# A change to a kernel

A Trainium2 kernel in raw Bass. Each change is traced through the code before it is run; then its result is given, and at the end why.

## The inputs

From the reference program:

~~~python
D_MODEL = 1024
BATCH = 1
SEQ = 256
DEPTH = 1
GRID_W = 64
CTX_LEN = 256
HEAD_DIM = 64
A_HEADS = 4
R_HEADS = 4
R_DK = 64
R_DV = 128
A_QK = A_HEADS * 2 * HEAD_DIM
A_V = A_HEADS * 2 * HEAD_DIM
R_QK = R_HEADS * R_DK
R_V = R_HEADS * R_DV
D_IN = 2 * A_QK + A_V + 2 * R_QK + 2 * R_V
D_MIX = A_V + R_V
Q_BLOCK = 128
RET_CHUNK = 128
ROPE_BASE = 10000.0
N_EXPERTS = 64
N_GROUPS = 8
TOPK_GROUPS = 4
TOP_K = 8
D_EXPERT = D_MODEL // 4
D_SHARED = D_MODEL // 4
ROUTED_SCALE = 2.5
MOE_BLOCK = 128
NORM_EPS = 1e-6
DEPTH_2 = 2
CHUNK = 64
N_EVEN = (DEPTH_2 + 1) // 2
N_ODD = DEPTH_2 // 2
DEEPNORM_ALPHA = (2.0 * DEPTH_2) ** 0.25
DEEPNORM_BETA = (8.0 * DEPTH_2) ** -0.25
D_FF = 2816
N_SUB = 3
LN_EPS = 1e-5
RMS_EPS = 1e-6
NEG_INF = -1e30
A_HEADS_2 = 8
A_HEAD_DIM = 64
A_WIDTH = A_HEADS_2 * A_HEAD_DIM
IDX_HEADS = 8
IDX_DIM = 64
TOPK_MAX = 256
SPARSE_Q_BLOCK = 32
B_HEADS = 4
B_HEAD_DIM = 128
B_WIDTH = B_HEADS * B_HEAD_DIM
CONV_K = 4
EVEN_IN = sum(EVEN_SIZES)
C_HEADS = 16
def setup_inputs(seed=0):
    out = dict(first_inputs(seed))
    for name, value in second_inputs(seed + 1).items():
        if name != "x":
            out[name + "_2"] = value
    return out
def setup_inputs(seed=0):
    import zlib
    import numpy as np
    out = dict(_drawn_inputs(seed))
    spreads = {}
    factors = {'lambda_k1': 8.0,
     'lambda_q2': 8.0,
     'mod_b_2': 3.779,
     'gdn_a_log_2': 8.0,
     'gdn_dt_bias_2': 2.959,
     'gdn_norm_g_2': 8.0,
     'mla_q_norm_g_2': 8.0,
     'mla_kv_norm_g_2': 8.0}
    for name, (base, spread) in spreads.items():
        noise = np.random.default_rng([zlib.crc32(name.encode()), seed]).standard_normal(out[name].shape)
        drawn = base * np.exp(spread * noise) if base else spread * noise
        out[name] = __import__('jax').numpy.asarray(drawn.astype(out[name].dtype))
    for name, factor in factors.items():
        out[name] = (out[name] * factor).astype(out[name].dtype)
    return out
~~~

## The kernel

This version passes the check below. Parts that the changes do not touch are left out, as marked.

~~~python
import math
from contextlib import ExitStack
import numpy as np
import concourse.bass as bass
from concourse import mybir
P = 128
D = 1024
KT = D // P
T = 256
TT = T // P
HALF = 256
N_EXP = 64
# ... lines 13 to 22 left out
C_QK = 96
# ... lines 24 to 36 left out
CAP = 64
N_BASE = N_EXP // 2
N_OVER = 16
N_PAIRS = N_BASE + N_OVER
N_BLOCKS = 2 * N_OVER
CELLS = 5
IN_FLIGHT = 2
PACED = CELLS
LOOKAHEAD = 4
NOWHERE = 1.0e6
FIRST_MODS = 12
DECAY_AT = (2, 4, 6)
SILU_AT = {10: (0,), 11: (1,), 12: (2, 3), 13: (4, 5)}
def pair_order():
    base, over = iter(range(N_BASE)), iter(range(N_BASE, N_PAIRS))
    kinds = "bbbb" + "obb" * 12 + "ob" * 4
    return [next(base) if k == "b" else next(over) for k in kinds]
def chunk_order():
    out = [0, 1]
    base, over = list(range(2, N_BASE // 2)), list(range(N_BASE // 2, N_PAIRS // 2))
    while base or over:
        out += over[:1] + base[:2]
        over, base = over[1:], base[2:]
    return out
HYB_COLS = [0, 256, 512, 768, 1536, 1792, 1024, 1280, 2120, 2376, 2632, 2888, 3144, 3400, 3664, 3920]
PAIRS = pair_order()
CHUNKS = chunk_order()
PARAMS = {}
_at = 0
for _name, _n in [("norm1_g", 8), ("norm2_g", 8), ("final_g", 8), ("c", 8), ("c_ctx", 8), ("c2", 8),
# ... lines 67 to 72 left out
def shape_constants():
    p = np.arange(P)
    ident = np.eye(P, dtype=np.float32)
    ones = np.ones((P, P), np.float32)
    t = np.arange(T)
    inv = (np.float32(10000.0) ** (-np.arange(16, dtype=np.float32) / np.float32(16))).astype(np.float32)
    d = p % 64
    axis, half, f = d // 32, (d % 32) // 16, d % 16
    pos = np.where(axis[:, None] == 0, (t // 64)[None, :], (t % 64)[None, :]).astype(np.float32)
    ang = (pos * inv[f][:, None]).astype(np.float32).astype(np.float64)
    cos, sin = np.cos(ang).astype(np.float32), np.sin(ang).astype(np.float32)
    swap = np.zeros((P, P), np.float32)
# ... lines 85 to 89 left out
    always = np.concatenate([ident, ones, cos, sin, swap], axis=1)
    i = np.arange(T)[None, :]
    fwd, bwd = [], []
    for kt in range(2):
# ... lines 94 to 96 left out
    for kt in range(2):
# ... lines 98 to 102 left out
    dist = np.concatenate(fwd + bwd, axis=1).astype(np.float32)
    dirs = np.concatenate(mf + mb, axis=1).astype(np.float32)
# ... lines 105 to 110 left out
    chunk = np.concatenate(levels + [ii >= jj, ii > jj], axis=1).astype(np.float32)
    rot = np.zeros((P, C_QK + 1), np.float32)
    for q in range(16):
        rot[64 + 16 + q, 64 + q] = -1.0
        rot[64 + q, 64 + 16 + q] = 1.0
        rot[64 + q, C_QK] = inv[q]
        rot[80 + q, C_QK] = inv[q]
    heads = np.zeros((4, 4 * P), np.float32)
    for h in range(4):
        heads[h, h * P:(h + 1) * P] = 1.0
    tok = np.arange(T)
    before = np.concatenate([(kt * P + p)[:, None] < tok[None, :] for kt in range(2)], axis=1).astype(np.float32)
    wide = lambda row: np.broadcast_to(np.asarray(row, np.float32)[None, :], (P, len(row)))
    own = np.stack([8 * p, 8 * (P + p), p + 1, P + p + 1], axis=1).astype(np.float32)
    rows = np.zeros((P, P), np.float32)
    rows[0:N_EXP] = p[0:N_EXP, None] * P + p[None, :] + 1
    moe = np.concatenate([wide(np.arange(1, CAP + 1)), own, wide(CAP * np.arange(N_BLOCKS)), wide(np.arange(N_BLOCKS)),
                          rows], axis=1).astype(np.float32)
    return {"k_before": before, "k_moe": moe, "k_heads": heads, "k_always": always, "k_dist": dist, "k_dirs": dirs, "k_chunk": chunk, "k_rot": rot}
def build(nc, A, out, h2_rows, moe_rows):
    F32 = mybir.dt.float32
    I32 = mybir.dt.int32
    ALU = mybir.AluOpType
    ACT = mybir.ActivationFunctionType
    AX = mybir.AxisListType.X
    ctx = ExitStack()
    with ctx:
        sems = {}
        def S(name):
            if name not in sems:
                sems[name] = ctx.enter_context(nc.semaphore(name))
            return sems[name]
        def sb(name, shape, dt=F32):
            return ctx.enter_context(nc.sbuf_tensor(name, shape, dt))
        BIG = sb("ring", [P, 17, SLOT])
# ... lines 146 to 153 left out
        GW = sb("expert_weight", [P, 2, T])
        RR = sb("rinv", [P, 2 * T])
        MEAN = sb("mean", [P, T])
        K0 = sb("always", [P, 896])
# ... lines 158 to 167 left out
        IDX = sb("moe_index", [P, N_PAIRS, 2], I32)
        EIDX = sb("moe_expert_rows", [P, N_BLOCKS], I32)
        WS = sb("moe_slot_weight", [P, N_PAIRS])
        PS = ctx.enter_context(nc.psum_tensor("ps", [P, 8, 512], F32))
        IDN, ONES = K0[:, 0:128], K0[:, 128:256]
# ... lines 173 to 193 left out
        uses = {}
        def take(name, bank, full=None, free=None):
# ... lines 196 to 213 left out
        def plan(name, bank, full=None, free=None):
            return settle(take(name, bank, full, free))
# ... lines 216 to 222 left out
        for n in range(8):
            load(A["ada_early"][n], SLOT, ("ada_slot_done", n // 2 + 1))
# ... lines 225 to 233 left out
        for n in range(12):
# ... lines 235 to 240 left out
            load(A["w_in"][n], SLOT, rel)
# ... lines 242 to 264 left out
                load(w[n], SLOT, u.full)
        plan_out("wout", A["w_out"])
        plan("ms_second", 0)
        plan("router", 1, free=("router_sigmoid", 1))
        for n in range(4):
            plan(f"h2t{n}", 3 + n)
        plan("sh_gate", 2, free=("hidden_ready", 1))
        plan("sh_up", 0, free=("hidden_ready", 1))
        plan("rank", 1)
        for n in range(4):
            plan(f"sh_y{n}", 3 + n, full=("units_down", 1))
# ... lines 276 to 281 stand in the diff
            plan(f"mx{i}b", 1)
            plan(f"mg{i}", 2 + i % 2)
# ... lines 284 to 289 stand in the diff
        OVER_AT = [i for i in range(N_PAIRS) if PAIRS[i] >= N_BASE]
        NEED = []
        for i in range(N_PAIRS + 1):
            if i in BASE_AT:
                NEED += [(BASE_AT.index(i), "up_a"), (BASE_AT.index(i), "up_b")]
            if i - 1 in BASE_AT:
                NEED.append((BASE_AT.index(i - 1), "down"))
        CELL = {part: n for n, part in enumerate(NEED)}
        def cell(q, part):
            b = 7 + 2 * ((CELL[q, part] + 1) % CELLS)
            return BIG[:, b:b + 2, :]
        def cell_read(n):
            q, part = NEED[n]
            return uses[f"my{BASE_AT[q]}b" if part == "down" else f"mg{BASE_AT[q]}"].full
        def cell_in(n):
            return (f"cell_in{n % CELLS}", 16 * (n // CELLS + 1))
        def back_in(tt, k):
            return (f"back_in{4 * tt + k // 2}", 16)
        posts_needed = {lp: CHUNKS.index(lp // 2) + 1 for lp in range(N_PAIRS)}
        ph = {}
        unit0 = 1
        ffns = 0
        def plan_units(tag, n, gate, up, down):
            nonlocal unit0, ffns
            q = Use()
            q.n, q.unit0, q.L0, q.sum0, q.down0 = n, unit0, len(loads), ffns * (n - 1 + FAST_CHUNKS), ffns * DOWN_CHUNKS
            q.turn0, q.made0 = 4 * ffns, ffns * (n - 1)
            for e in range(n):
                used = ("hidden_ready", unit0 + e + 1)
                a = 4 * (e % 2)
                if e == 0:
# ... lines 321 to 343 left out
        def plan_ffn(tag, l, s):
            plan_units(tag, FFN_UNITS, A["ffn_gate"][2 * l + s], A["ffn_up"][2 * l + s], A["ffn_down"][2 * l + s])
# ... lines 346 to 372 left out
        for n, kind in enumerate(hyb_slots):
# ... lines 374 to 376 left out
            load(A["hyb_in"][n], SLOT, u.full)
        def plan_attn(tag, heads):
            for h in range(heads):
# ... lines 380 to 418 left out
        plan_out("hout", A["hyb_w_out"])
# ... lines 420 to 425 left out
        for n, w in enumerate([256, 256, 160]):
            u = plan(f"ml{n}", n, free=("latent_copied", n + 1))
            load(A[f"mla_in{n}"], KT * w, u.full)
# ... lines 429 to 435 left out
        for n in range(4):
            load(A["mla_q_up"][n], 3 * 384, uses[f"mq{2 * n + 1}"].full)
# ... lines 438 to 443 left out
        for n in range(2):
            load(A["mla_kv_up"][n], 2 * 1024, uses[f"mv{2 * n + 1}"].full)
        plan_attn("mla", 16)
        plan_out("mout", A["mla_w_out"])
# ... lines 448 to 450 left out
        def wait(eng, pair):
            eng.wait_ge(S(pair[0]), pair[1])
        def slot_view(L, width, kt=KT):
# ... lines 454 to 468 left out
        EB = ar(7168, 4, T)
        SD = AXS.rearrange("p (s k) t -> p s k t", s=2)
        ATTM = HID[:, :, :, :].rearrange("p a b t -> p (a b) t")
        RETM = U_IN[:, 4:8, :]
        MSQ = ar(13568, KT, T)
        SEL4 = ar(17664, 4, P)
        DIST = SQ[:, :, :].rearrange("p (a k) t -> p a k t", a=2)
        ADROW = [buf[0:2, a].rearrange("p b t -> p (b t)") for buf in (SIL, HID) for a in range(2)]
        ROWS = ar(0, 2, 8, D)
        H2T = SQ[:, :, :].rearrange("p (t a) n -> p t (a n)", t=2)
# ... lines 479 to 484 stand in the diff
        SH_UP = BIG[:, 2:4, :].rearrange("p a n -> p (a n)").rearrange("p (k g n) -> p k g n", k=KT, g=2)
        SH_DOWN = BIG[:, 4, :].rearrange("p (k n) -> p k n", k=2)
        C_ROW = AACC[:, :, :].rearrange("p a n -> p (a n)")
        C2_EARLY = SIL[:, :, :, :].rearrange("p a b t -> p (a b t)")
        P1 = MEAN[:, 0:4 * N_PAIRS].rearrange("p (l t b) -> p l t b", t=2, b=2)
        DW = K0[:, 256:256 + 12 * N_PAIRS].rearrange("p (l t b c) -> p l t b c", t=2, b=2, c=3)
        OH = [GW[:, :, :].rearrange("p a t -> p (a t)").rearrange("p (q s) -> p q s", s=CAP),
              BC[:, :].rearrange("p (q s) -> p q s", s=CAP)]
        BEFORE = GW
        C_SLOT, C_ROW0, C_TOK, C_J64, C_J = MC[:, 0:64], MC[:, 64:66], MC[:, 66:68], MC[:, 68:100], MC[:, 100:132]
# ... lines 495 to 497 left out
        TAB = PS[:, 7, 0:6 * N_PAIRS].rearrange("p (l c) -> p l c", c=6)
# ... lines 499 to 532 left out
        VV = ar(10752, 2, D)
# ... lines 534 to 588 left out
        y_of = lambda kt: PS[:, 4 + kt // 2, (kt % 2) * T:(kt % 2 + 1) * T]
        pi32 = float(np.float32(math.pi))
# ... lines 591 to 594 left out
        def _(sp):
            for s in range(2):
                sp.dma_start(XS[:, s].rearrange("p k t -> p (k t)"), A["streams"][s]).then_inc(S("streams_in"), 16)
            sp.dma_start(K0[:, :], A["k_always"][:, :]).then_inc(S("always_in"), 16)
            def fetch(L):
                view, n = loads[L]
                if L >= SLOTS:
                    wait(sp, released[L - SLOTS])
                sp.dma_start(WR[:, L % SLOTS, 0:n], view).then_inc(S(f"weights_in{L % SLOTS}"), 16)
# ... lines 604 to 608 left out
            def shared(name, dst, slots):
                for slot in slots:
                    wait(sp, released[18 + slot])
                sp.dma_start(dst, A[name]).then_inc(S(f"{name}_in"), 16)
            def base(q, part, *free):
                n = CELL[q, part]
                if n >= CELLS:
                    wait(sp, cell_read(n - CELLS))
                for f in free:
                    wait(sp, f)
                if n >= PACED:
                    wait(sp, cell_in(n - IN_FLIGHT))
                if part == "down":
                    src = A["exp_down"][2 * q * P:(2 * q + 2) * P, :].rearrange("(e p) n -> p e n", e=2)
                else:
                    expert = 2 * q + (part == "up_b")
                    src = A["exp_up"][expert * P:(expert + 1) * P, :].rearrange("p (a n) -> p a n", a=2)
                sp.dma_start(cell(q, part), src).then_inc(S(cell_in(n)[0]), 16)
            shared("shared_up", BIG[:, 2:4, :].rearrange("p a n -> p (a n)"), (0, 1))
            base(0, "up_a", uses["do3"].full, ("ret_weights", 4))
            base(0, "up_b", uses["ro3"].full)
            base(1, "up_a", ("mix_ready", 1))
            base(1, "up_b")
            shared("shared_down", BIG[:, 4, :], (2,))
            base(0, "down", released[23])
            for n in range(4):
                wait(sp, uses[f"h2t{n}"].free)
            for tt in range(TT):
                sp.dma_start(h2_rows[tt * P:(tt + 1) * P, :], H2T[:, tt, :]).then_inc(S("h2_stored"), 16)
# ... lines 638 to 655 stand in the diff
            fetch_all(ph["ffn1"].L0, FFN_LOADS)
            fetch_all(ph["ffn2"].L0, FFN_LOADS)
            fetch_all(L_MLA, 3)
            fetch_all(L_QUP, 4)
            fetch_all(L_KVUP, 2)
            fetch_all(out_loads["mout"], 4)
            fetch_all(ph["ffn3"].L0, FFN_LOADS)
            for n in range(4):
                sp.wait_ge(S("result_ready"), 2 * n + 2)
                sp.dma_start(out[:, 2 * n:2 * n + 2, :], X[:, 2 * n:2 * n + 2, :]).then_inc(S("out_stored"), 16)
            sp.wait_ge(S("out_stored"), 16 * 4)
        @block.tensor
        def _(pe):
# ... lines 669 to 671 left out
            def open_bank(name):
                u = uses[name]
                if u.prev is not None:
                    wait(pe, u.prev.free)
                return PS[:, u.bank]
            def full(ins, name):
                ins.then_inc(S(uses[name].full[0]), 1)
# ... lines 679 to 696 left out
            for q in range(16):
                if q % 4 == 0:
                    pe.wait_ge(S("ada_row_copied"), q // 4 + 1)
                last = nc.tensor.transpose(b[:, 2 * q:2 * q + 2], ADROW[q // 4][:, (q % 4) * P:(q % 4 + 1) * P],
                                           IDN[0:2, 0:2])
# ... lines 702 to 744 left out
            def diff_scores(u):
# ... lines 746 to 748 left out
                for m in range(2):
                    b = PS[:, uses[f"ds{u}a"].bank + m]
                    full(mm(b[:, :], DQ[64 * m:64 * m + 64, h, qt * P:(qt + 1) * P], DK[64 * m:64 * m + 64, h, :],
                            start=True, stop=True), f"ds{u}" + "ab"[m])
# ... lines 753 to 759 left out
            def diff_turn(u):
                pe.wait_ge(S("diff_weights"), u + 1)
                b = open_bank(f"dt{u}")
                for kb in range(4):
                    last = nc.tensor.transpose(b[:, kb * P:(kb + 1) * P], PR[:, u % 2, 0, kb * P:(kb + 1) * P], IDN)
                full(last, f"dt{u}")
            def ret_scores(h):
# ... lines 767 to 769 left out
                for m in range(2):
# ... lines 771 to 775 left out
                    full(last, f"rs{h}" + "ab"[m])
# ... lines 777 to 860 left out
            for kt in range(KT):
# ... lines 862 to 864 left out
                for tt in range(TT):
# ... lines 866 to 868 left out
            for n in range(4):
                b = open_bank(f"h2t{n}")
                tt, half = n // 2, n % 2
                for q in range(4):
                    last = nc.tensor.transpose(b[:, q * P:(q + 1) * P], U_IN[:, 4 * half + q, tt * P:(tt + 1) * P], IDN)
# ... lines 874 to 887 left out
            for kt in range(TT):
# ... lines 889 to 898 left out
            def table(k):
                pe.wait_ge(S("onehot"), k + 1)
                for a in range(2):
                    lp = 2 * CHUNKS[k] + a
                    for tt in range(TT):
                        last = mm(TAB[:, lp, :], OH[k % 2][:, 4 * a + 2 * tt:4 * a + 2 * tt + 2, :],
# ... lines 905 to 911 left out
            for q, src in enumerate((ROUTE_G, ROUTE_D)):
                for tt in range(TT):
                    last = nc.tensor.transpose(b[0:N_EXP, q * T + tt * P:q * T + (tt + 1) * P], src[:, tt, :], IDN)
            full(last, "ov_a")
            b = open_bank("ov_b")
            for tt in range(TT):
                nc.tensor.transpose(b[0:N_EXP, tt * P:(tt + 1) * P], ROUTE_W[:, tt, :], IDN)
            for q, src in enumerate((OV_BEG, OV_END)):
                last = nc.tensor.transpose(b[0:N_EXP, T + q * P:T + (q + 1) * P], src, IDN)
            full(last, "ov_b")
            pe.wait_ge(S("routed"), CHOSEN)
            for q in range(3):
                for tt in range(TT):
                    mm(OVP[:, q, tt, :], OV_T[:, q, tt * P:(tt + 1) * P], OV_SEL, start=True, stop=True)
            full(mm(OVE, C_EROW, OV_SEL, start=True, stop=True), "ov_p")
            def gather_in(i):
                bs = [open_bank(f"mx{i}{x}") for x in "ab"]
                pe.wait_ge(S(f"rows_in{i % LOOKAHEAD}"), 16 * (i // LOOKAHEAD + 1))
                for k in range(KT):
                    last = nc.tensor.transpose(bs[k // 4][:, (k % 4) * P:(k % 4 + 1) * P], XG[i % LOOKAHEAD][:, k * P:(k + 1) * P], IDN)
                    if k % 4 == 3:
                        full(last, f"mx{i}{'ab'[k // 4]}")
            def gate_up(i):
                b = open_bank(f"mg{i}")
                for x in "ab":
# ... lines 937 to 952 left out
            def hidden_turn(i):
# ... lines 954 to 956 left out
                for m in range(2):
                    last = nc.tensor.transpose(b[:, m * P:(m + 1) * P], h[:, m, :], IDN)
                full(last, f"mh{i}")
            def down(i):
                bs = [open_bank(f"my{i}{y}") for y in "ab"]
# ... lines 962 to 971 left out
                for y in range(2):
# ... lines 973 to 976 left out
                    full(last, f"my{i}{'ab'[y]}")
            gather_in(0)
            for i in range(N_PAIRS):
                gate_up(i)
                if i:
                    hidden_turn(i - 1)
                if i + 1 < N_PAIRS:
                    gather_in(i + 1)
                if i:
                    down(i - 1)
                for k in (2 + 2 * i, 3 + 2 * i):
                    if k < len(CHUNKS):
                        if k % 2 == 0:
# ... lines 990 to 1007 stand in the diff
            def fast(banks, w, sums, turned, src, k0, half, sums_at, first=True, last=True):
                x, y = (PS[:, b, :] for b in banks)
                at = lambda z, r: z[:, r * P:(r + 1) * P]
                block = lambda i, j: w[:, j * half:(j + 1) * half, i * P:(i + 1) * P]
                tok = lambda j, t: src[:, k0 + j * half:k0 + (j + 1) * half, t * P:(t + 1) * P]
                terms = [(at(x, 0), block(0, 0), tok(0, 0)), (at(y, 0), block(0, 1), tok(1, 0)),
                         (at(y, 2), block(1, 1), turned[:, 3]), (at(x, 1), sums[:, 0], turned[:, 0]),
                         (at(x, 3), sums[:, 1], turned[:, 1]), (at(x, 2), sums[:, 2], turned[:, 2]),
                         (at(y, 1), sums[:, 3], tok(1, 1))]
                for n, (dst, a, b) in enumerate(terms):
# ... lines 1018 to 1023 left out
            def units(tag, phase, norm):
# ... lines 1025 to 1048 left out
                def down(p, c):
# ... lines 1050 to 1065 left out
                    else:
                        for kt in range(DOWN_KT[c]):
                            for m in range(2):
                                ins = mm(y_of(6 + m), w[:, kt, m * P:(m + 1) * P], HIDA[:, k0 + kt, :],
# ... lines 1070 to 1101 left out
            def indexer():
# ... lines 1103 to 1108 left out
                for tt in range(TT):
# ... lines 1110 to 1115 left out
                for n in range(8):
                    r = slice(64 * (n % 2), 64 * (n % 2) + 64)
                    b = open_bank(f"ix{n}")
                    for qt in range(TT):
# ... lines 1120 to 1155 left out
            def scores_of(tag, score):
                def scores(h):
                    b = open_bank(f"{tag}_s{h}")
                    for qt in range(TT):
# ... lines 1160 to 1163 left out
            def attention(tag, heads, scores, value, probs, att, beside=None, begun=False):
                k0 = {"dsa": 0, "mla": 8}[tag]
                def product(h):
# ... lines 1167 to 1170 left out
                    for kb in range(TT):
                        last = mm(o[:, (h % 2) * T:(h % 2 + 1) * T], value(h // 2, kb), att[:, h % 2, kb, :],
                                  start=kb == 0, stop=kb == TT - 1)
# ... lines 1174 to 1180 left out
                for h in range(heads):
                    if h + 2 < heads:
# ... lines 1183 to 1185 left out
                    for kb in range(TT):
                        for qt in range(TT):
                            last = nc.tensor.transpose(b[:, kb * T + qt * P:kb * T + (qt + 1) * P],
                                                       probs[:, h % 2, qt, kb * P:(kb + 1) * P], IDN)
# ... lines 1190 to 1194 left out
                product(heads - 1)
# ... lines 1196 to 1214 left out
            for n in range(2, BZ_AT):
                if n == 6:
                    indexer()
                if n == BZ_AT - 1:
# ... lines 1219 to 1222 left out
                    for tt in range(TT):
                        mm(b[0:4, tt * P:(tt + 1) * P], s_g[:, 4 * tt:4 * tt + 4], incl_, start=True, stop=True)
                    for tt in range(TT):
                        last = nc.tensor.transpose(b[0:4, T + tt * P:T + (tt + 1) * P], s_beta[:, 4 * tt:4 * tt + 4], IDN)
# ... lines 1227 to 1233 left out
            for tt in range(TT):
                last = nc.tensor.transpose(b[:, 4 * tt:4 * tt + 4], GRW[:, tt * P:(tt + 1) * P], IDN[0:4, 0:4])
# ... lines 1236 to 1250 left out
            def values_turned(n):
                b = open_bank(f"gd_v{n}")
                for m in range(4):
                    h, tt = 2 * n + m // 2, m % 2
                    last = nc.tensor.transpose(b[:, m * P:(m + 1) * P], QKV[:, 8 + h, tt * P:(tt + 1) * P], IDN)
                full(last, f"gd_v{n}")
            def keys_turned():
                b = open_bank("gd_k0")
                for h in range(4):
                    last = nc.tensor.transpose(b[:, h * P:(h + 1) * P], QKV[:, 4 + h, 0:P], IDN)
                full(last, "gd_k0")
            for n in range(2):
                pe.wait_ge(S("inv_masked"), n + 1)
                b = open_bank(f"gx0_{n}")
                for m in range(4):
                    last = nc.tensor.transpose(b[:, m * P:(m + 1) * P], GOFF[:, 4 * n + m, :], IDN)
# ... lines 1267 to 1378 left out
            for n in range(2):
# ... lines 1380 to 1390 left out
                for tt in range(TT):
# ... lines 1392 to 1409 left out
        def _(act):
# ... lines 1411 to 1413 left out
            def full(name):
                wait(act, uses[name].full)
                return PS[:, uses[name].bank]
            def freed(ins, name):
                ins.then_inc(S(uses[name].free[0]), 1)
            act.dma_start(COLS[:, :], A["cols"]).then_inc(S("cols_in"), 16)
# ... lines 1420 to 1433 left out
            act.dma_start(SQ[:, :, :].rearrange("p a t -> p (a t)"), A["k_dist"][:, :]).then_inc(S("router_in"), 16)
            act.dma_start(RW[:, :, :].rearrange("p k n -> p (k n)"), A["router"]).then_inc(S("router_in"), 16)
            act.dma_start(BEFORE[:, :, :].rearrange("p a n -> p (a n)"), A["k_before"][:, :]).then_inc(S("router_in"), 16)
            act.dma_start(MC[:, :], A["k_moe"][:, :]).then_inc(S("router_in"), 16)
# ... lines 1438 to 1463 left out
            def diff_exp(u):
# ... lines 1465 to 1467 left out
                for m in range(2):
                    b = full(f"ds{u}" + "ab"[m])
# ... lines 1470 to 1538 left out
            def y_copy(i):
                b = full(f"my{i}a")
                if i == 2:
                    act.wait_ge(S("h2_stored"), 32)
                if i >= 4:
                    act.wait_ge(S(f"y_out{i % 4}"), 16 * (i // 4))
                freed(go(YB[i % 4][:, 0:512], b, ACT.Copy), f"my{i}a")
            xt_copy(0)
            for i in range(N_PAIRS):
                silu(i)
                if i + 1 < N_PAIRS:
# ... lines 1550 to 1552 left out
            y_copy(N_PAIRS - 1)
# ... lines 1554 to 1592 left out
            def exps_of(tag, logits, probs):
                def exps(h):
# ... lines 1595 to 1597 left out
                    for qt in range(TT):
# ... lines 1599 to 1636 left out
            def attention(tag, heads, exps, att, beside=None, begun=False):
# ... lines 1638 to 1646 left out
                for h in range(heads):
# ... lines 1648 to 1654 left out
                    if h + 2 < heads:
# ... lines 1656 to 1660 left out
                pair_out(heads // 2 - 1)
# ... lines 1662 to 1718 left out
            for n in range(2):
# ... lines 1720 to 1724 left out
                for tt in range(TT):
# ... lines 1726 to 1732 left out
        def _(pool):
            def spread(dst, src, name):
                pool.dma_start(dst, src.to_broadcast([P] + list(src.shape[1:]))).then_inc(S(name), 16)
            pool.dma_start(SM[:, 0:80], A["spread_small"]).then_inc(S("spread_in"), 16)
            pool.dma_start(BC[:, 0:256], A["spread_lambda"]).then_inc(S("spread_in"), 16)
            pool.dma_start(POSC[:, :], A["position_cols"]).then_inc(S("spread_in"), 16)
            spread(POSI[:, :], A["positions_2"][0:1, :], "spread_in")
            pool.wait_ge(S("ada_slot_done"), 3)
            spread(C_ROW, A["c_row"], "c_row_in")
            def mod_load(key, src):
                slot, k = mod_at[key]
                if k:
                    pool.wait_ge(S(f"mod_used{slot}"), k)
                pool.dma_start(MR[:, slot, :], src).then_inc(S(f"mod_in{slot}"), 16)
            for a in range(ADA_LATE):
                mod_load(("ada", a), A["ada_late"][a])
                if a == 1:
                    pool.wait_ge(S("h_ready"), 2)
                    pool.dma_start(DIRS[:, :, :, :].rearrange("p a b t -> p (a b t)"), A["k_dirs"][:, :]).then_inc(
                        S("dirs_in"), 16)
                    spread(C2_EARLY, A["c2_row"], "dirs_in")
            for m in range(FIRST_MODS):
                mod_load(("first", m), A["mod_w"][0, m])
            def gather(i):
                lp = PAIRS[i]
                pool.wait_ge(S("posted"), posts_needed[lp])
                if i < LOOKAHEAD:
                    pool.wait_ge(S("h2_stored"), 32)
                    wait(pool, uses["ov_b" if i < 2 else "sh_up"].full)
                else:
                    wait(pool, uses[f"mx{i - LOOKAHEAD}b"].full)
                nc.gpsimd.indirect_dma_start(XG[i % LOOKAHEAD], None, h2_rows[:, :],
                                             bass.IndirectOffsetOnAxis(ap=IDX[:, lp, 1:2], axis=0),
                                             bounds_check=T - 1, oob_is_err=False).then_inc(S(f"rows_in{i % LOOKAHEAD}"), 16)
            def overflow(k, kind):
                dst, w = (OVER_UP, A["exp_up"]) if kind == "up" else (OVER_DOWN, A["exp_down"])
# ... lines 1769 to 1773 left out
                        for slot in (3, 4):
                            wait(pool, released[18 + slot])
                else:
                    o = OVER_AT[k - 1]
                    wait(pool, uses[f"mg{o}" if kind == "up" else f"my{o}b"].full)
                for e in range(2):
                    nc.gpsimd.indirect_dma_start(dst[e], None, w,
                                                 bass.IndirectOffsetOnAxis(ap=EIDX[:, 2 * k + e:2 * k + e + 1], axis=0),
                                                 bounds_check=N_EXP * P - 1, oob_is_err=False).then_inc(
                        S(f"over_{kind}"), 16)
            def scatter(i):
                wait(pool, uses[f"my{i}a"].free)
                wait(pool, uses[f"my{i}b"].free)
                nc.gpsimd.indirect_dma_start(moe_rows[:, :], bass.IndirectOffsetOnAxis(ap=IDX[:, PAIRS[i], 0:1], axis=0),
                                             YB[i % 4], None, bounds_check=8 * T - 1, oob_is_err=False).then_inc(
                    S(f"y_out{i % 4}"), 16)
            def mod_loads(tag, a0=0, z=None):
                l, j0, n = MODS[tag]
                for a in range(a0, z or n):
                    mod_load((tag, a), A["mod_w"][l, j0 + a])
            for i in range(LOOKAHEAD):
                gather(i)
            up_turn = {0: 0}
            down_turn = {1: 0}
            for k in range(1, N_OVER):
                up_turn[OVER_AT[k - 1] + 1] = k
                down_turn[OVER_AT[k - 1] + 2] = k
            for i in range(N_PAIRS):
                if i + LOOKAHEAD < N_PAIRS:
                    gather(i + LOOKAHEAD)
                if i in up_turn:
# ... lines 1805 to 1813 stand in the diff
            mod_loads("hyb", 0, 2)
            pool.wait_ge(S("u_ready"), 5)
            nc.gpsimd.memset(CIN[:, :, 0:3], 0.0).then_inc(S("pads_zero"), 1)
            pool.dma_start(IKW[:, :, :].rearrange("p k n -> p (k n)"), A["hyb_ikw"]).then_inc(S("tables_in"), 16)
            pool.dma_start(KCH, A["k_chunk"].rearrange("p (a n) -> p a n", a=9)).then_inc(S("tables_in"), 16)
            pool.dma_start(HSEL[0:4], A["k_heads"].rearrange("p (a n) -> p a n", a=4)).then_inc(S("tables_in"), 16)
            mod_loads("hyb", 2)
            pool.wait_ge(S("u_ready"), 12)
            for tag in ("ffn1", "ffn1_end", "ffn2", "ffn2_end"):
                mod_loads(tag)
            pool.wait_ge(S("u_ready"), 17)
            pool.dma_start(KROT, A["k_rot"][:, :]).then_inc(S("rot_in"), 16)
            mod_loads("mla")
        @block.vector
        def _(dve):
# ... lines 1829 to 1837 left out
            def full(name):
                wait(dve, uses[name].full)
                return PS[:, uses[name].bank]
            def freed(ins, name):
                tell(ins, *uses[name].free)
# ... lines 1843 to 1846 left out
            def ts_(out_, a, s1, op0, s2=None, op1=None):
                if op1 is None:
                    return V.tensor_scalar(out_, a, s1, None, op0)
                return V.tensor_scalar(out_, a, s1, s2, op0, op1)
            def stt(out_, a, s1, b, op0, op1):
                return V.scalar_tensor_tensor(out=out_, in0=a, scalar=s1, in1=b, op0=op0, op1=op1)
# ... lines 1853 to 1866 left out
            def log1p_exp(k):
# ... lines 1868 to 1873 left out
                for c in (15, 13, 11, 9, 7, 5, 3):
                    link(stt(t(5), t(5), 1.0 / c, t(4), AD, M))
                link(stt(t(6), t(5), 1.0, t(3), AD, M))
# ... lines 1877 to 1885 left out
            freed(ts_(RR[:, :], b, 1.0 / D, M, NORM_EPS, AD), "ms_first")
# ... lines 1887 to 1895 left out
            link(stt(MODE[:, 8:16, :], MODE[:, 8:16, :], 1.0, g, AD, M))
# ... lines 1897 to 1903 left out
            tell(stt(s_logg, t(6), -2.0, t(0), M, AD), "logg", 1)
# ... lines 1905 to 1959 left out
            def diff_weigh(u):
# ... lines 1961 to 1965 left out
                tell(stt(PR[:, u % 2, 0, :], PR[:, u % 2, 0, :], s_r[:, k:k + 1], PR[:, u % 2, 1, :], M, AD),
# ... lines 1967 to 1975 left out
            def ret_weigh(h):
# ... lines 1977 to 1980 left out
                tell(stt(flat, PS[:, b0:b0 + 2, :].rearrange("p a n -> p (a n)"), 0.125, flat, M, M), "ret_weights", h + 1)
# ... lines 1982 to 1990 left out
            link(V.tensor_copy(SEL4[0:4], IDN[0:4, 0:4].unsqueeze(2).to_broadcast([4, 4, P])))
# ... lines 1992 to 2021 left out
            for n in range(2):
                b = full(f"ha{n}")
                ins = stt(MIX[:, 2 * n:2 * n + 2, :].rearrange("p a t -> p (a t)"), ATTM[:, 2 * n:2 * n + 2].rearrange("p a t -> p (a t)"),
# ... lines 2025 to 2029 left out
            link(stt(RG, RETM, col("ret_g"), RG, M, M))
# ... lines 2031 to 2042 left out
            def add_products(tag, gate, base, dst):
                for kt in range(KT):
                    if kt % 2 == 0:
                        full(f"{tag}{kt // 2}")
                    ins = stt(dst[:, kt, :], y_of(kt), gate[:, kt:kt + 1], base[:, kt, :], M, AD)
                    if kt % 2:
                        freed(ins, f"{tag}{kt // 2}")
            link(stt(sc2, MODA[:, 16:24], 1.0, col("norm2_g", 0, 8), AD, M))
            add_products("wout", MODA[:, 0:8], X, X)
            def rms(name, eps):
                b = full(name)
                freed(ts_(RR[:, 0:T], b[:, 0:T], 1.0 / D, M, eps, AD), name)
# ... lines 2055 to 2069 left out
            for tt in range(TT):
                V.tensor_copy(DW[:, :, tt, :, 1], C_TOK[:, tt:tt + 1].unsqueeze(1).to_broadcast([P, N_PAIRS, 2]))
            for tt in range(TT):
# ... lines 2073 to 2077 left out
            for tt in range(TT):
# ... lines 2079 to 2084 left out
            for tt in range(TT):
# ... lines 2086 to 2094 left out
            for tt in range(TT):
# ... lines 2096 to 2098 left out
            for tt in range(TT):
# ... lines 2100 to 2102 left out
            for tt in range(TT):
# ... lines 2104 to 2111 left out
            for tt in range(TT):
                ins = stt(P1[:, 0:N_BASE, tt, :], by_pair(pos)[:, :, tt], 1.0, by_pair(ROUTE_X)[:, :, tt], AD, M)
            link(ins)
            def onehot(k):
                if k >= 2:
                    dve.wait_ge(S("table_full"), k - 1)
                lp = 2 * CHUNKS[k]
                want = P1[:, lp:lp + 2].rearrange("p l t b -> p (l t b)").unsqueeze(2).to_broadcast([P, 8, CAP])
                tt_(OH[k % 2], want, over(C_SLOT, 8), ALU.is_equal).then_inc(S("onehot"), 1)
            def post(k):
                dve.wait_ge(S("table_full"), 2 * (k // 2) + 2)
                lps = slice(2 * CHUNKS[k], 2 * CHUNKS[k] + 2)
                away = s_tmp[:, 4 * (k % 2):4 * (k % 2) + 4].rearrange("p (l c) -> p l c", c=2)
                for b in range(2):
                    r = slice(64 * b, 64 * b + 64)
                    got = TAB[r, lps, 3 * b:3 * b + 3]
                    V.tensor_copy(WS[r, lps], got[:, :, 2])
                    ins = ts_(away[r], got[:, :, 0:2], 0.5, ALU.is_lt, NOWHERE, M)
# ... lines 2130 to 2136 stand in the diff
            count = b[:, 128:192]
            link(ts_(OV_N, count, 64.0, ALU.is_gt))
            for c in (128.0, 192.0):
                ins = stt(OV_N, count, c, OV_N, ALU.is_gt, AD)
                if c == 128.0:
                    link(ins)
            freed(ins, "rank")
            link(V.tensor_tensor_scan(OV_END, ONES[:, 0:N_EXP], OV_N, 0.0, M, AD))
            link(tt_(OV_BEG, OV_END, OV_N, SU))
            link(ts_(OV_OFF, OV_BEG, 64.0, M, -64.0, AD))
            link(tt_(ROUTE_G, ROUTE_X, over(OV_OFF, 2), M))
            for tt in range(TT):
# ... lines 2149 to 2155 left out
            tell(stt(OV_SEL, C_J[0:N_EXP], OV_LO, OV_TMP, ALU.is_ge, M), "routed", CHOSEN)
            for kt in range(KT):
                b = full(f"sh_y{kt // 2}")
                ins = stt(X[:, kt, :], b[:, (kt % 2) * T:(kt % 2 + 1) * T], MODA[:, 24 + kt:25 + kt], X[:, kt, :], M, AD)
# ... lines 2160 to 2162 left out
            for tt in range(TT):
# ... lines 2164 to 2168 left out
            link(stt(EIDX[:, :], OVE, -0.75, s_tmp[:, 8:40], AD, AD))
# ... lines 2170 to 2176 left out
            def gated(i):
                dve.wait_ge(S("silu_done"), i + 1)
                b = PS[:, uses[f"mg{i}"].bank]
                done(stt(HID[:, i % 2, 0, :], SIL[:, i % 2, 0, :], WS[:, PAIRS[i]:PAIRS[i] + 1], b[:, HALF:2 * HALF], M, M),
# ... lines 2181 to 2184 left out
            def y_copy(i):
                b = full(f"my{i}b")
                if i == 2:
                    dve.wait_ge(S("h2_stored"), 32)
                if i >= 4:
                    dve.wait_ge(S(f"y_out{i % 4}"), 16 * (i // 4))
                done(V.tensor_copy(YB[i % 4][:, 512:1024], b), f"my{i}b")
            xt_copy(0)
            for i in range(N_PAIRS):
                for k in (2 * i, 2 * i + 1):
                    if i and k < len(CHUNKS):
                        post(k)
                for k in (2 * i + 2, 2 * i + 3):
                    if k < len(CHUNKS):
                        onehot(k)
                if i:
                    ht_copy(i - 1)
                gated(i)
                if i + 1 < N_PAIRS:
                    xt_copy(i + 1)
# ... lines 2205 to 2210 stand in the diff
                block = lambda i, j: w[..., j * half:(j + 1) * half, i * P:(i + 1) * P]
                link(tt_(dst(0), block(1, 0), block(1, 1), AD))
                link(tt_(dst(1), dst(0), block(0, 0), SU))
                tt_(dst(2), block(0, 0), block(1, 0), SU)
                return tt_(dst(3), block(0, 1), dst(1), SU)
            def slot_in(L):
                dve.wait_ge(S(f"weights_in{L % SLOTS}"), 16 * (L // SLOTS + 1))
            def up_weight_sums(tag, e):
                q = ph[tag]
                L = q.L0 + 2 * e
# ... lines 2221 to 2312 left out
            for k in range(0, 8, 2):
                wait(dve, back_in(0, k))
                if k == 0:
                    link(tt_(ROWS[:, 0, 0, :], ROWS[:, 0, 0, :], ROWS[:, 0, 1, :], AD))
                else:
                    link(tt_(ROWS[:, 0, k, :], ROWS[:, 0, k, :], ROWS[:, 0, k + 1, :], AD))
                    link(tt_(ROWS[:, 0, 0, :], ROWS[:, 0, 0, :], ROWS[:, 0, k, :], AD))
# ... lines 2320 to 2355 left out
            def layer_norm(k, tag, ytag):
# ... lines 2357 to 2361 left out
                def product(kt):
                    y = HID[:, 0, kt % 2, :] if ffn and kt < 6 else y_of(kt)
                    return stt(AXS[:, kt, :], y, g1c[:, kt:kt + 1], AXS[:, kt, :], M, AD)
# ... lines 2365 to 2400 left out
                freed(ts_(MEAN[:, :], b[:, 0:T], -1.0 / D, M), f"{tag}_sum")
                link(tt_(RR[:, T:2 * T], MEAN[:, :], MEAN[:, :], M))
                b = full(f"{tag}_sq")
                freed(stt(RR[:, 0:T], b[:, 0:T], 1.0 / D, RR[:, T:2 * T], M, SU), f"{tag}_sq")
# ... lines 2405 to 2427 left out
            def visible(dst):
                for qt in range(TT):
# ... lines 2430 to 2434 left out
            link(ts_(IWAB[:, :, 0:8], IWAB[:, :, 0:8], float(np.float32(IDX_HEADS ** -0.5)), M))
            for n in range(8):
                dve.wait_ge(S("relu_done"), n + 1)
                for qt in range(TT):
# ... lines 2439 to 2441 left out
                    else:
                        ins = stt(SCORE[:, qt, :], r, IWAB[:, qt, n:n + 1], SCORE[:, qt, :], M, AD)
# ... lines 2444 to 2449 left out
            for qt in range(TT):
# ... lines 2451 to 2455 left out
                link(stt(NM[:, qt, :], WORK, -2e38, VIS[:, qt, :], ALU.is_le, M))
            link(ts_(NM, NM, -NEG, M, NEG, AD))
            for qt in range(TT):
# ... lines 2459 to 2468 left out
            link(stt(s_g, t(6), 2.0, s_kd, M, AD))
# ... lines 2470 to 2472 left out
            tell(stt(gv, gv, -1.0, over(s_nega, 2), M, M), "gates", 1)
# ... lines 2474 to 2484 left out
            def alibi(lg, b, h):
                return stt(lg, flat(DISTP), -float(np.float32(2.0 ** (-(h + 1)))), b, M, AD)
            dsa_soft = soft_of("dsa", LOG, alibi)
            for c in range(12):
# ... lines 2489 to 2496 left out
                for k in range(1, 4):
                    ins = stt(QKV[:, c, :], CIN[:, c, k:k + T], col("conv", 12 * k + c), QKV[:, c, :], M, AD)
# ... lines 2499 to 2502 left out
            def delta_beside(h):
# ... lines 2504 to 2530 left out
                if h in (5, 6):
                    for n in range(2 * h - 10, 2 * h - 8):
                        b = full(f"l2s{n}")
                        x = flat(QKV[:, 2 * n:2 * n + 2, :])
                        freed(stt(x, x, float(np.float32(P ** -0.5)), b, M, M) if n < 2 else tt_(x, x, b, M), f"l2s{n}")
            def attention(tag, heads, soft, probs, beside=None, begun=False):
# ... lines 2537 to 2540 left out
                for h in range(heads):
# ... lines 2542 to 2546 left out
                    if h + 2 < heads:
# ... lines 2548 to 2564 left out
            eye = over(IDN, 4)
# ... lines 2566 to 2619 left out
            link(stt(BZ, OT, col("gdn_g"), BZ, M, M))
# ... lines 2621 to 2640 left out
            c3 = float(np.float32(2 * math.pi - c1 - c2))
            link(ts_(NN, ANG, float(np.float32(1 / (2 * math.pi))), M, magic, AD))
            link(ts_(NN, NN, -magic, AD))
            for c in (c1, c2, c3):
                link(stt(ANG, NN, -c, ANG, M, AD))
# ... lines 2646 to 2648 left out
            tell(ts_(MCOS[R96], NN, -1.0, M, float(np.float32(math.pi / 2)), AD), "angles", 1)
# ... lines 2650 to 2656 left out
            for kt in range(3):
                link(stt(CQ[:, kt, :], CQ[:, kt, :], col("q_g", kt), MTMP[:, 0:T], M, M))
            for kt in range(2):
                ins = stt(CKV[:, kt, :], CKV[:, kt, :], col("kv_g", kt), MTMP[:, T:2 * T], M, M)
# ... lines 2661 to 2676 left out
            attention("mla", 16, soft_of("mla", MLOG, lambda lg, b, h: stt(lg, b, float(np.float32(C_QK ** -0.5)), flat(MNM), M, AD)),
# ... lines 2678 to 2694 left out
def layouts(inputs):
# ... lines 2696 to 2707 left out
    out["position_cols"] = g["positions_2"][0].reshape(TT, P).T
    out["c_row"] = g["c"].reshape(1, D)
    out["c2_row"] = g["c_2"].reshape(1, D)
    ada = g["ada_w"][0]
    out["ada_early"] = tiles(ada[:, 0:2 * D], HALF)
    out["ada_late"] = dot_tiles(ada[:, 2 * D:])
# ... lines 2714 to 2723 left out
    out["shared_down"] = by_rows(g["shared_w2"][0], np.arange(D))
# ... lines 2725 to 2741 left out
def kernel(**inputs):
# ... lines 2743 to 2750 left out
    out = nc.dram_tensor("out", (P, KT, T), mybir.dt.float32, kind="ExternalOutput").ap()
    h2_rows = nc.dram_tensor("h2_rows", (T, D), mybir.dt.float32, kind="Internal").ap()
    moe_rows = nc.dram_tensor("moe_rows", (8 * T, D), mybir.dt.float32, kind="Internal").ap()
    build(nc, aps, out, h2_rows, moe_rows)
    r = run_bass_kernel_spmd(nc, [arrays], core_ids=[0])
    return r.results[0]["out"].transpose(2, 1, 0).reshape(1, T, D)
~~~

## The check

Each version is built for the chip and then run in the instruction-level simulator with its race detector on. The run must end, and the outputs must be finite and agree with the reference within bounds. A version can fail by a data race, a semaphore race, a deadlock, NaN or inf, wrong values, a read of memory that it has not written, or a refusal by the build. The simulator fills memory that was never written with NaN and refuses most reads of bytes that still belong to an earlier tile.

## Change 1, to the kernel above

~~~diff
--- before.py
+++ after.py
@@ -276,6 +276,7 @@
         plan("ov_a", 0)
         plan("ov_b", 1)
         plan("ov_p", 7, free=("posted", 3))
+        N_SENT = N_PAIRS - 2
         plan("moe_tab", 7, full=("table_full", len(CHUNKS)), free=("posted", len(CHUNKS)))
         for i in range(N_PAIRS):
             plan(f"mx{i}a", 0)
@@ -284,6 +285,7 @@
             plan(f"mh{i}", 4)
             plan(f"my{i}a", 5)
             plan(f"my{i}b", 6)
+        plan("moe_sel", 0)
         for n in range(4):
             plan(f"moe_r{n}", 4 + n, free=("x_ready", 2) if n == 3 else None)
         BASE_AT = [i for i in range(N_PAIRS) if PAIRS[i] < N_BASE]
@@ -479,6 +481,7 @@
         halves = lambda x: [x[:, 4 * b:4 * b + 4, :].rearrange("p a n -> p (a n)") for b in range(2)]
         XG = halves(AXS) + halves(U_IN)
         XGT = [MIX[:, 4 * b:4 * b + 4, :].rearrange("p a (c n) -> p a c n", c=2) for b in range(2)]
+        SLOT_OF = XG[(N_PAIRS - 3) % LOOKAHEAD][:, 0:2 * T]
         YB = [MR[:, 0, 0:D], MR[:, 0, D:2 * D]] + halves(SQ)
         OVER_UP = [BIG[:, 1 + 2 * e:3 + 2 * e, :].rearrange("p a n -> p (a n)") for e in range(2)]
         OVER_DOWN = [BIG[:, 5 + e, :] for e in range(2)]
@@ -638,18 +641,18 @@
             for q, part in NEED[CELLS:]:
                 base(q, part)
             first_units = ph["ffn0"].L0
+            for b in range(4):
+                sp.wait_ge(S(f"y_out{b}"), 16 * len(range(b, N_SENT, 4)))
+            back = moe_rows.rearrange("(t p k) n -> t p k n", t=2, p=P)
+            for k in range(0, 8, 2):
+                for tt in (1, 0):
+                    sp.dma_start(ROWS[:, tt, k:k + 2, :], back[tt, :, k:k + 2, :]).then_inc(S(back_in(tt, k)[0]), 16)
             for slot in range(SLOTS):
                 o = OVER_AT[-1]
                 last = uses[f"mg{o}"].full if slot < 3 else uses[f"my{o}b"].full if slot < 5 else cell_read(
                     max(n for n in range(len(NEED)) if n % CELLS == 4))
                 wait(sp, last)
                 fetch(first_units + slot)
-            for b in range(4):
-                sp.wait_ge(S(f"y_out{b}"), 16 * N_PAIRS // 4)
-            back = moe_rows.rearrange("(t p k) n -> t p k n", t=2, p=P)
-            for k in range(0, 8, 2):
-                for tt in (1, 0):
-                    sp.dma_start(ROWS[:, tt, k:k + 2, :], back[tt, :, k:k + 2, :]).then_inc(S(back_in(tt, k)[0]), 16)
             fetch_all(first_units + SLOTS, FFN_LOADS - SLOTS)
             fetch_all(L_HYB, 16)
             fetch_all(out_loads["hout"], 4)
@@ -990,18 +993,30 @@
                             pe.wait_ge(S("posted"), k)
                         table(k)
             hidden_turn(N_PAIRS - 1)
+            b = open_bank("moe_sel")
+            last_hot = OH[(len(CHUNKS) - 1) % 2]
+            for q in range(4):
+                last = nc.tensor.transpose(b[:, q * P:(q + 1) * P], last_hot[:, 2 * q:2 * q + 2, :].rearrange("p a s -> p (a s)"), IDN)
+            full(last, "moe_sel")
             down(N_PAIRS - 1)
             for n in range(4):
                 open_bank(f"moe_r{n}")
+            wait(pe, uses["moe_sel"].free)
+            for x in "ab":
+                wait(pe, uses[f"my{N_PAIRS - 1}{x}"].free)
+            for kt in range(KT):
+                for j in range(2):
+                    mm(y_of(kt), YB[(N_SENT + j) % 4][:, kt * P:(kt + 1) * P], SLOT_OF[:, j * T:(j + 1) * T],
+                       start=kt % 2 == 0 and j == 0, stop=False)
             for k in range(0, 8, 2):
                 wait(pe, back_in(1, k))
                 for k in (k, k + 1):
                     for kt in range(KT):
                         mm(y_of(kt)[:, P:2 * P], ROWS[:, 1, k, kt * P:(kt + 1) * P], IDN,
-                           start=k == 0 and kt % 2 == 0, stop=k == 7 and kt % 2 == 1)
+                           start=False, stop=False)
             pe.wait_ge(S("routed"), ADDED)
             for kt in range(KT):
-                last = nc.tensor.transpose(y_of(kt)[:, 0:P], ROWS[:, 0, 0, kt * P:(kt + 1) * P], IDN)
+                last = mm(y_of(kt)[:, 0:P], ROWS[:, 0, 0, kt * P:(kt + 1) * P], IDN, start=False, stop=kt % 2 == 1)
                 if kt % 2:
                     full(last, f"moe_r{kt // 2}")
             squares_sum("ms_third", 6)
@@ -1805,9 +1820,8 @@
                     overflow(up_turn[i], "up")
                 if i in down_turn:
                     overflow(down_turn[i], "down")
-                if i:
+                if 0 < i <= N_SENT:
                     scatter(i - 1)
-            scatter(N_PAIRS - 1)
             pool.wait_ge(S("x_ready"), 2)
             mod_loads("ffn0")
             mod_loads("ffn0_end")
@@ -2130,7 +2144,11 @@
                 link(ins)
                 for b in range(2):
                     r = slice(64 * b, 64 * b + 64)
-                    ins = stt(IDX[r, lps, :], TAB[r, lps, 3 * b:3 * b + 2], -0.75, away[r], AD, AD)
+                    if k < len(CHUNKS) - 1:
+                        ins = stt(IDX[r, lps, :], TAB[r, lps, 3 * b:3 * b + 2], -0.75, away[r], AD, AD)
+                    else:
+                        stt(IDX[r, lps, 0:1], TAB[r, lps, 3 * b:3 * b + 1], -0.75, away[r, :, 0:1], AD, AD)
+                        ins = ts_(IDX[r, lps, 1:2], TAB[r, lps, 3 * b + 1:3 * b + 2], -0.75, AD, 0.0, ALU.max)
                 tell(ins, "posted", k + 1)
             onehot(0)
             onehot(1)
@@ -2205,6 +2223,8 @@
                 if i:
                     y_copy(i - 1)
             ht_copy(N_PAIRS - 1)
+            b = full("moe_sel")
+            freed(V.tensor_copy(SLOT_OF, b), "moe_sel")
             y_copy(N_PAIRS - 1)
             def weight_sums(w, dst):
                 half = w.shape[-2] // 2
~~~

### Trace

1. The hunks in order.
- Plan: adds `N_SENT = 46` and a bank 0 use `moe_sel` after the pair plans.
- Views: adds `SLOT_OF` = `XG[45 % 4]` = `XG[1]`, columns 0 to 511.
- SP: `y_out` waits shrink to the first 46 scatters, and the eight `ROWS` loads move ahead of the loop of final waits and `fetch(first_units + slot)`.
- PE: four transposes of the last one-hot into bank 0, then 16 matmuls with `YB` and `SLOT_OF`. The later matmuls become accumulating ones.
- Pool: scatters 46 and 47 go.
- DVE `post`: the last chunk's gather index is clamped at 0.
- DVE tail: a copy of bank 0 to `SLOT_OF`.

2. Are the new `y_out` counts right? Scatters now run for i-1 = 0..45. Residues 0 and 1 get 12 each, residues 2 and 3 get 11 each. `len(range(b, 46, 4))` gives 12, 12, 11, 11, so the waits are 192, 192, 176, 176. `y_copy(46)` waits for `y_out2` >= 176 and `y_copy(47)` for `y_out3` >= 176; both are met. No deadlock here.

3. Is bank 0 free for `moe_sel`? Its previous use there is `mx47a`. `open_bank("moe_sel")` waits for that free, which DVE or ACT gives in the last `xt_copy`. DVE waits for `moe_sel.full` after `ht_copy(47)`, and PE issues the transposes after `hidden_turn(47)`. The bank order holds, and PE's later `down(47)` does not need the DVE copy, so no cycle appears. The 512 fp32 columns fill one 2 KiB bank.

4. Is `SLOT_OF` free? `XG[1]` last served pair 45; its transposes preceded the transposes of pair 47 and `moe_sel` on PE. No gather 49 exists. DVE writes after `moe_sel.full`, so the write is ordered after those reads. The DVE copy is PSUM to SBUF, which is legal.

5. Do the accumulation flags hold? Banks 4 to 7 each get one start, on an even kt with j = 0, covering columns 0 to 255. The odd kt then finds its bits clear and overwrites. The Trainium skill's PSUM page allows this: the start clears bits over the whole bank and quadrants, and disjoint columns then overwrite. The later additions find set bits. This closes.

6. Which memory does `ROWS` occupy? `ROWS = ar(0, 2, 8, D)` is 16384 floats, 64 KiB per partition. The definition of `ar` is left out, but its place is constrained. `BIG` has 17 slots of 2048 floats (`KT*HALF`), 136 KiB. `SEL4 = ar(17664, 4, P)` needs at least 18176 floats, 71 KiB. A separate arena plus `BIG` would be about 207 KiB, which leaves about 1 KiB of the ≈208 KiB that the Trainium skill's SBUF page gives, yet `K0` alone takes 3.5 KiB and `AXS`, `U_IN`, `MIX`, `SQ` 8 KiB each. So the arena shares `BIG`.

7. Which slots? `shared` waits for `released[18 + slot]` with slots 0, 1 for `BIG[:, 2:4]` and slot 2 for `BIG[:, 4]`. The prefetch loop waits for up-weight readers for slots below 3, `OVER_DOWN` readers (`BIG` 5, 6) for 3 and 4, and `n % CELLS == 4` cells (`BIG` 7, 8) above. So `WR` covers `BIG` 2 to 8. The old code loaded `ROWS` after filling `WR` with weights used later, so `ROWS` avoids 2 to 8. Eight consecutive slots that do so are 9 to 16, the same slots as four of the five cells.

8. Which cells are live at the end? `PAIRS`: "bbbb", twelve "obb", four "ob"; i=46 is pair 47 (overflow) and i=47 is base pair 31. `NEED` has 96 entries; the last three are n=93 `up_a`, n=94 `up_b`, n=95 `down`, all of base pair 31. `cell` gives 7 + 2*(94 % 5) = 15, then 7 + 2*0 = 7, then 7 + 2*1 = 9. So `down` for i=47 sits in `BIG` 9 and 10, and `up_a` in 15 and 16.

9. What orders the first `ROWS` loads after those readers? SP waits only for scatters 0..45, which prove `my45` was evacuated. PE then still has `gate_up(46)`, `down(45)` already done, `gate_up(47)`, `down(46)` and `down(47)`. The load with tt=0, k=0 writes floats 0 to 2047 of the arena, `BIG` slot 9, where `down(47)` reads the expert weights. No wait on `uses["my47b"].full` stands before it; previously scatter 47, through the `y_out` count, supplied that order. Load tt=1, k=4 likewise writes slot 15 with no wait for `gate_up(47)`. Even the slot loop's waits, which included `mg47`, now come after.

10. Does SP queue order help against the weight DMA itself? `base(31, "down")` is issued earlier on SP, but the DMA page says a later DMA may complete before an earlier one; the queue does not order these two writes, a wait on the completion semaphore does. The `ROWS` load into slot 9 does not wait for `cell_in(95)`. That is a second unordered pair of writes.

11. Are the replaced scatters the right ones? `chunk_order` ends in 23, so the last one-hot `OH[1]` describes pairs 46 and 47. `YB[2]` holds i=46, pair 47, and `YB[3]` holds i=47, pair 31. The product uses hot of 46 with pair 47's rows and hot of 47 with pair 31's rows. The mapping is mismatched. Pair 31's rows in `moe_rows`, for experts 62 and 63, are never written either, yet `back` reads all 2048 rows. On the printed lines nothing zeroes them, so never-written DRAM would enter `ROWS`.

12. Does the `post` clamp help? It applies to pairs 46 and 47 only; it keeps gathers in bounds and leaves pair 31 unaffected.

13. Weighing. Two faults stand besides the mismatched mapping. The unordered load over live cells comes on every schedule, since no wait covers the last pair's weight reads. The unwritten rows would bring NaN, as experts 62 and 63 are expected to hold tokens. Both start at the moved load block. The unordered accesses are expected to be reported first, with NaN or a never-written read the next likeliest.

Verdict before the run: it fails with a data race (chance of passing: 3 in 100).

### Result

The version failed with a data race.

~~~text
RaceCondition: Single-core race (core 0)
WRITE(ring) without proper synchronization with prior op READ(ring) which is PE instruction #2342, but this WRITE is only synchronized with PE instructions through #2332. The current op is SDMA packets on HWDGE queue of SP (qSPDynamicHW) engines 0,1,2,3,4,5,6,7,8,9,10,11,12,13,14,15 (#128 on engine 0).
Prior Instruction I-3979 :  PE Matmult out=[dt.float32@ps_set+263680:[[4096, 64], [1, 512]]] in=[dt.float32@ring_set+16384:[[34816, 128], [1, 512]], dt.float32@h_set+3648:[[4096, 128], [1, 64]]] start_tensor_calc=False stop_tensor_calc=False tile_size=(128, 64) tile_position=(0, 64) 
Current Instruction I-396 :  SP DMACopy out=[dt.float32@ring_set+16384:[[34816, 128], [1, 2048]]] in=[dt.float32@moe_rows_set:[[8192, 128], [1, 2048]]] queue=qSPDynamicHW mode=Copy oob_is_err=True cce_op=AluOpType.bypass single_packet=False ant_dge_precooked=True  update:S[back_in0]+=16
~~~

## Trying a fix

Step 9 found the missing order; steps 7 and 9 place it one slot off. `ring_set+16384` is `BIG` slot 8, the second half of cell n=94 (7 and 8), which `gate_up(47)` reads into bank 3; `back_in0` writes it. `down(47)` reads 9 and 10. Step 11's swapped one-hots and unwritten `moe_rows` also need repair.

~~~diff
--- before.py
+++ after.py
@@ -307,5 +307,5 @@
             return (f"cell_in{n % CELLS}", 16 * (n // CELLS + 1))
         def back_in(tt, k):
-            return (f"back_in{4 * tt + k // 2}", 16)
+            return (f"back_in{4 * tt + k // 2}", 32)
         posts_needed = {lp: CHUNKS.index(lp // 2) + 1 for lp in range(N_PAIRS)}
         ph = {}
@@ -635,4 +635,8 @@
             shared("shared_down", BIG[:, 4, :], (2,))
             base(0, "down", released[23])
+            blank = A["k_moe"][N_EXP:P, 132:132 + P].unsqueeze(1).to_broadcast([N_EXP, 8 * T // N_EXP, P])
+            cleared = moe_rows.rearrange("(p a) n -> p a n", p=N_EXP)
+            for c in range(KT):
+                sp.dma_start(cleared[:, :, c * P:(c + 1) * P], blank).then_inc(S(f"back_in{c}"), 16)
             for n in range(4):
                 wait(sp, uses[f"h2t{n}"].free)
@@ -647,4 +651,6 @@
             for k in range(0, 8, 2):
                 for tt in (1, 0):
+                    if tt == 0 and k < 4:
+                        wait(sp, cell_read(len(NEED) - 2 + k // 2))
                     sp.dma_start(ROWS[:, tt, k:k + 2, :], back[tt, :, k:k + 2, :]).then_inc(S(back_in(tt, k)[0]), 16)
             for slot in range(SLOTS):
@@ -995,7 +1001,9 @@
             hidden_turn(N_PAIRS - 1)
             b = open_bank("moe_sel")
-            last_hot = OH[(len(CHUNKS) - 1) % 2]
             for q in range(4):
-                last = nc.tensor.transpose(b[:, q * P:(q + 1) * P], last_hot[:, 2 * q:2 * q + 2, :].rearrange("p a s -> p (a s)"), IDN)
+                lp = PAIRS[N_SENT + q // 2]
+                hot = OH[CHUNKS.index(lp // 2) % 2]
+                s0 = 4 * (lp % 2) + 2 * (q % 2)
+                last = nc.tensor.transpose(b[:, q * P:(q + 1) * P], hot[:, s0:s0 + 2, :].rearrange("p a s -> p (a s)"), IDN)
             full(last, "moe_sel")
             down(N_PAIRS - 1)
@@ -1798,4 +1806,7 @@
                         S(f"over_{kind}"), 16)
             def scatter(i):
+                if i == 0:
+                    for c in range(KT):
+                        pool.wait_ge(S(f"back_in{c}"), 16)
                 wait(pool, uses[f"my{i}a"].free)
                 wait(pool, uses[f"my{i}b"].free)
~~~

The waits for cells 94 and 95 precede the writes of slots 8, 9, 10 and 15, and PE needs no row before `down(47)`, so no cycle forms. Chunks 15 and 23 stand in `OH[0]` and `OH[1]`, matching pairs 31 and 47. Zeros from `k_moe` fill `moe_rows` before scatter 0, counted on the existing `back_in` semaphores, whose later waits rise to 32. Risks are the broadcast DRAM source and left-out writers of `GW`; they look moderate. Chance of passing: 70 in 100.

The patched version passed the check.

The pass shows that the added waits remove the race. It does not show that the zero fill or the new one-hot choice was needed, since neither was tested alone; no chip ran the patched version. The one-hots were mismatched rather than swapped: change 1 took those of pairs 46 and 47 for the rows of pairs 47 and 31. The patch cures the fault and keeps scatters 46 and 47 out. It gives up some overlap: the last five `ROWS` loads and the first ffn0 fetches now follow `down(47)`, and eight DMAs clear `moe_rows`.

## Why change 1 failed

The deciding rule is the message's: a write to `ring` has to be synchronised with the engine that read those bytes before. The Trainium skill's architecture page, "The Big Picture", likewise calls unsynchronised concurrent access to one memory a real hazard.

Before the change, all 48 scatters and the slot loop's wait on `cell_read` stood ahead of the loads. A chip could multiply by overwritten weights (not run).

The trace in hindsight. The forecast was right. Step 9 decided it by asking which waits precede the `ROWS` loads, but some statements in steps 7 and 9 are false. Step 7: "`WR` covers `BIG` 2 to 8" and "9 to 16"; `WR` ends at slot 7 and `ROWS` is slots 8 to 15, so `ROWS` neither avoids slot 8 nor takes "the same slots as four of the five cells". Step 6's own 18176 floats would overrun 34816 from slot 9. Step 9: tt=0, k=0 in "`BIG` slot 9, where `down(47)` reads"; it is slot 8, which `gate_up(47)` reads. "tt=1, k=4 likewise writes slot 15"; it writes 14. "PE then still has `gate_up(46)`"; that precedes `down(45)`.

Step 7 inferred from left-out definitions. Step 11's two further faults stand in the code, unsettled by the runs. The patched version lacks both: `moe_sel` takes the one-hots of pairs 47 and 31, and zeros fill `moe_rows` before scatter 0.

To carry over. When loads into reused ring slots are moved ahead of other waits, map each load to its slots and check that the waits still ahead of it order it after the earlier reads and writes of each. Test an inferred base against the largest offset the code uses from it.
